# Transformer layer: two gated FFNs around a sparse-attention and retention mixer

A Trainium2 kernel in Tile, and a series of changes to it. Each change is traced through the code, then its result is given.

The kernel runs one layer over 1024 tokens of width 1024, keeping the residual stream transposed in `hT` as eight blocks of 128 partitions. The operands of the main projections are split into a high and a low `F32R` part, and each pair of blocks is multiplied by three TensorE matmuls accumulated in PSUM. `out_seven` computes an output projection as seven block products instead of eight, chunk by chunk: `fetch` loads blocks into a list of free SBUF slots, `ops` forms sums on GpSimd and splits them on ScalarE, VectorE and GpSimd, and `post` gathers products in `acc` or adds them to `hT` through `residual`. `squares` accumulates the squared residual for the next norm, whose generator `then` is advanced between the last products. The framework orders engines and DMAs from the tiles each instruction reads and writes, and reuses a slot only after all accesses to its previous tile.

## The kernel

This version passes the check below. Parts that the changes do not touch are left out, as marked.

~~~python
import itertools
import math
from contextlib import ExitStack
import numpy as np
import concourse.bass as bass
import concourse.tile as tile
from concourse import mybir
F32 = mybir.dt.float32
F32R = mybir.dt.float32r
AF = mybir.ActivationFunctionType
ALU = mybir.AluOpType
AX = mybir.AxisListType
PSUM = bass.MemoryType.PSUM
DRAM = bass.MemoryType.DRAM
P = 128
T = 1024
D = 1024
KD = D // P
NT = T // P
H2 = 512
F = 2816
NF = F // P
EPS = 1e-6
LAG = 500
REG1 = 4
WF = (4, 4)
WM = (3, 3)
LB = 2
RB = 2
FN = "po"
PG = (9, 8, 0)
MN = 0
BW = 6
BP = 5
RI = 1
RG = 2
RK = 2
XC = 5
W0 = 4
KS = 1
W1 = 1
SD = 1
CH = (4, 4, 3)
SPN = 4
SLOTS = ("u0h", "u0l", "raw", "raw", "raw", "raw", "u1h", "u1l")
PREF = ("raw", "u0h", "u0l", "u1h", "u1l")
REG2 = 2
NS = 3
HP = None
TD = 1
PD = 1
SUBP = 1
PN = 0
PB = ((0, 1), (1, 1), (0, 2), (1, 2), (0, 0), (1, 0))
NL = 2
LATE = 3
FILL = ((6, 5, 4), (6, 5, 3, 2, 1, 0), (6, 5, 4, 3, 2, 1), (7, 6, 5, 4, 3))
SL = 300
PL = 1
X1, X2 = 2, 4
NPT = 3
def drain(*gens):
    for g in gens:
        for _ in g:
            pass
def weave(main, fill, n):
    done = 0
    for i, _ in enumerate(main, 1):
        while done < i * n:
            next(fill, None)
            done += 1
def f32(ap):
    return ap.bitcast(F32)
class Layer:
    def __init__(self, ctx, tc, ins, out):
        self.ctx, self.tc, self.nc, self.I, self.out = ctx, tc, tc.nc, ins, out
    def setup(self):
        nc, I = self.nc, self.I
        const = self.ctx.enter_context(self.tc.tile_pool(name="const", bufs=1))
        self.const = const
        self.ident = const.tile([P, P], F32, name="ident")
        nc.sync.dma_start(self.ident, I["k_ident"])
        self.ones = const.tile([P, P], F32, name="ones")
        nc.vector.memset(self.ones, 1.0)
        self.eps = const.tile([P, 1], F32, name="eps")
        nc.vector.memset(self.eps, EPS)
        self.cols = const.tile([P, 104], F32, name="cols")
        self.silu_c = const.tile([P, KD], F32, name="silu_c")
        self.mod = const.tile([P, 72], F32, name="mod")
        self.ab = const.tile([P, 9, KD], F32, name="ab")
    def columns(self, pool, ps):
        nc, I = self.nc, self.I
        rows = pool.tile([P, P], F32, name="ada_acc", bufs=1)
        nc.scalar.dma_start(rows[80:88, :], I["c"].rearrange("o (j p) -> (o j) p", p=P))
        nc.scalar.dma_start(rows[0:72, :], I["ada_b"].rearrange("o (j p) -> (o j) p", p=P))
        nc.scalar.dma_start(rows[72:80, :], I["norm1_w"].rearrange("o (j p) -> (o j) p", p=P))
        pt = ps.tile([P, H2], F32, name="po")
        nc.tensor.transpose(pt[:, :88], rows[:88, :], self.ident[:88, :88])
        nc.vector.tensor_copy(self.cols[:, :88], pt[:, :88])
        nc.scalar.activation(self.silu_c, self.cols[:, 80:88], AF.Silu)
    def more_columns(self, ps):
        nc = self.nc
        rows = self.tmp.tile([P, P], F32, name="t1", bufs=2)
        for i, n in enumerate(("norm2_w", "norm3_w")):
            nc.sync.dma_start(rows[8 * i:8 * i + 8, :], self.I[n].rearrange("o (j p) -> (o j) p", p=P))
        pt = ps.tile([P, H2], F32, name="po")
        nc.tensor.transpose(pt[:, :16], rows[:16, :], self.ident[:16, :16])
        nc.vector.tensor_copy(self.cols[:, 80:96], pt[:, :16])
    def scale_pair(self, e, pool, ps):
        nc = self.nc
        w = pool.tile([P, KD, 2 * P], F32, name="fw", bufs=4)
# ... lines 112 to 114 left out
        acc = self.tmp.tile([P, 2 * P], F32, name="t2", bufs=2)
# ... lines 116 to 121 left out
        pm = ps.tile([P, H2], F32, name="pm")
# ... lines 123 to 128 left out
    def shift(self, pool):
        nc = self.nc
        acc = None
        for k in range(0, KD, 2):
            w = pool.tile([P, 2, D], F32, name="fw", bufs=4)
# ... lines 134 to 141 left out
    def ada(self, j, pool, ps):
        nc = self.nc
        acc = pool.tile([P, D], F32, name="ada_acc", bufs=1)
        for k in range(KD):
            w = self.W.tile([P, D], F32, name="raw", bufs=self.wr)
# ... lines 147 to 152 left out
        m = pool.tile([P, KD], F32, name="ada_m", bufs=2)
        for g in range(2):
            pm = ps.tile([P, 4, P], F32, name="po")
# ... lines 156 to 159 left out
    def ada_end(self, j, pm):
        nc = self.nc
        m = self.mod[:, 8 * j:8 * j + 8]
        nc.vector.tensor_add(m, pm[:, 0:KD], self.cols[:, 8 * j:8 * j + 8])
        i, kind = divmod(j, 3)
        if kind == 1:
            nc.vector.scalar_tensor_tensor(self.ab[:, j, :], m, 1.0, self.cols[:, 72 + 8 * i:80 + 8 * i],
                                           op0=ALU.add, op1=ALU.mult)
        elif kind == 2:
            nc.vector.tensor_scalar(self.ab[:, j, :], m, 1.0 if i == 1 else 0.5, None, op0=ALU.mult)
    def load_x(self, pool, ps, hf, state, xb, junk):
        nc = self.nc
        sq = pool.tile([P, 4], F32, name="x_sq", bufs=2)
# ... lines 173 to 179 left out
        for t, x in enumerate(xs, 4 * hf):
            nc.scalar.activation(junk, x.rearrange("p (a b) -> p a b", a=2), AF.Square, accum_out=sq[:, t - 4 * hf:t - 4 * hf + 1])
            for g in range(2):
                p = ps.tile([P, 4, P], F32, name="po")
                for i in range(4):
                    nc.tensor.transpose(p[:, i, :], x[:, (4 * g + i) * P:(4 * g + i + 1) * P], self.ident)
                eng = nc.scalar.copy if g or hf else nc.vector.tensor_copy
                eng(self.hAll[:, 4 * g:4 * g + 4, t * P:(t + 1) * P], p)
    def squares(self, d, hf, pool, state):
        nc = self.nc
        h = self.hT[d][:, hf * H2:(hf + 1) * H2]
        if hf not in state:
            state[hf] = pool.tile([P, H2], F32, name="sqacc", bufs=2)
            nc.scalar.activation(state[hf], h, AF.Square)
        else:
            q = self.tmp.tile([P, H2], F32, name="t1", bufs=2)
            nc.scalar.activation(q, h, AF.Square)
            (nc.vector if d == (3 if hf else 7) else nc.gpsimd).tensor_add(state[hf], state[hf], q)
    def rstd_cols(self, hf, pool, sums, state):
        nc = self.nc
        if ("x", hf) in state:
            sums = state.pop(("x", hf))
        else:
            for i in range(4):
                nc.tensor.matmul(sums[:, i:i + 1], state[hf][:, i * P:(i + 1) * P], self.ones[:, 0:1],
                                 start=True, stop=True)
        r = pool.tile([P, 4], F32, name="rstd", bufs=2)
        nc.scalar.activation(r, sums[:, 0:4], AF.Sqrt, bias=self.eps, scale=1.0 / D)
        nc.vector.reciprocal(r, r)
        return r
    def norm(self, i, hf, u, pool, state):
        ps = self.psA.tile([P, 2, H2], F32, name="s")
        with self.tc.high_priority():
            bc = self.norm_bc(hf, pool, ps[:, 0, :], ps[:, 1, :], state)
        u.append(self.half(hf))
        for d in range(KD):
            yield
            self.norm_u(i, hf, u, d, bc)
    def norm_bc(self, hf, pool, sums, bc, state):
        nc = self.nc
        r = self.rstd_cols(hf, pool, sums, state)
        dg = self.tmp.tile([P, 4, P], F32, name="tn", bufs=2)
        nc.vector.tensor_mul(dg, self.ident[:, None, :].to_broadcast([P, 4, P]), r[:, :, None].to_broadcast([P, 4, P]))
        nc.tensor.matmul(bc, self.ones, dg.rearrange("p j q -> p (j q)"), start=True, stop=True)
        return bc
    def norm_u(self, i, hf, u, d, bc, shift=True, pool_lo=2):
# ... lines 226 to 229 left out
        t = self.tmp.tile([P, H2], F32, name="tn", bufs=2)
# ... lines 231 to 239 left out
        else:
            t2 = self.tmp.tile([P, H2], F32, name="tg", bufs=2)
            nc.gpsimd.tensor_scalar(t2, t, b, 1.0, op0=ALU.add, op1=ALU.mult)
            nc.gpsimd.tensor_sub(ul, t2, f32(uh))
    def split(self, raw, shape):
        nc = self.nc
        w = self.W.tile([P, 2] + shape[1:], F32R, name="wp", bufs=self.wb)
        hi, lo = w[:, 0], w[:, 1]
        with self.tc.high_priority():
            nc.scalar.copy(hi, raw)
            self.sub.tensor_sub(lo, raw, f32(hi))
        return hi, lo
    def open_W(self, name, bufs, raws):
        self.wb, self.wr = bufs, raws
        self.c_w = ExitStack()
        self.W = self.pool(self.c_w, name)
    def weights(self, src, shape):
        raw = self.W.tile(shape, F32, name="raw", bufs=self.wr)
        i = self.nc.sync.dma_start(raw, src)
        if self.after is not None:
            self.tc.add_manual_dep(i.ins if hasattr(i, "ins") else i, self.after, mybir.DependencyInfo(
                mybir.DependencyClass.Sync, mybir.DependencyReason.DATA), reason="order")
        return self.split(raw, shape)
    def mm3(self, ps, pairs):
        nc = self.nc
        n = len(pairs)
        for k, ((wh, wl), (mh, ml)) in enumerate(pairs):
            for q, (a, b) in enumerate(((wh, mh), (wh, ml), (wl, mh))):
                nc.tensor.matmul(ps, a, b, start=k == 0 and q == 0, stop=k == n - 1 and q == 2)
    def mm_u(self, ps, w, u, hf):
        self.mm3(ps, [((w[0][:, k, :], w[1][:, k, :]), (u[hf][0][:, k, :], u[hf][1][:, k, :])) for k in range(KD)])
    def combine(self, u, pool, us, first):
        nc = self.nc
        T2, T3, T4 = [tuple(pool.tile([P, 4, H2], F32R, name="t%d%s" % (i, x)) for x in "hl") for i in (2, 3, 4)]
        t1 = first.tile([P, 4, H2], F32, name="t1f")
        def quarter(eng, r, c, d, t):
            eng.tensor_add(t, f32(u[c][0][:, 4 * r + d, :]), f32(u[c][1][:, 4 * r + d, :]))
            return t
        def put(dst, d, t):
            nc.scalar.copy(dst[0][:, d, :], t)
            nc.vector.tensor_sub(dst[1][:, d, :], t, f32(dst[0][:, d, :]))
        for d in range(4):
            x = [self.tmp.tile([P, H2], F32, name=t, bufs=2) for t in ("t2", "tn", "tg")]
# ... lines 283 to 297 left out
    def wset(self, src, ca, cb, pool):
        nc = self.nc
        raw = []
        for c in (ca, cb):
            raw.append(self.W.tile([P, KD, P], F32, name="raw", bufs=self.wr))
            nc.sync.dma_start(raw[-1], src[:, :, c:c + P])
        a, b = raw
        def put(t):
            n = t.shape[1]
            w = self.W.tile([P, 2, n, P], F32R, name="wp", bufs=self.wb)
            with self.tc.high_priority():
                nc.scalar.copy(w[:, 0], t)
                nc.vector.tensor_sub(w[:, 1], t, f32(w[:, 0]))
            return [(w[:, 0, k:k + 4], w[:, 1, k:k + 4]) for k in range(0, n, 4)]
        a1, a2 = put(a)
        s = pool.tile([P, KD, P], F32, name="S", bufs=2)
        r = pool.tile([P, KD, P], F32, name="S", bufs=2)
# ... lines 315 to 323 left out
    def wset_n(self, src, ca, cb, pool):
        nc = self.nc
        n = 2 * P
        def load(r, c):
            t = self.W.tile([P, 4, n], F32, name="raw", bufs=self.wr)
            nc.sync.dma_start(t, src[:, 4 * r:4 * r + 4, c:c + n])
            return t
        def put(t):
            w = self.W.tile([P, 2, 4, n], F32R, name="wp", bufs=self.wb)
            with self.tc.high_priority():
                nc.scalar.copy(w[:, 0], t)
                nc.vector.tensor_sub(w[:, 1], t, f32(w[:, 0]))
            return w[:, 0], w[:, 1]
        b1, b2, a1, a2 = load(0, cb), load(1, cb), load(0, ca), load(1, ca)
        s1, s2 = [pool.tile([P, 4, n], F32, name="S", bufs=2) for _ in range(2)]
# ... lines 339 to 349 left out
    def seven(self, prod, sink):
        nc = self.nc
        def tmp(tag):
            return self.tmp.tile([P, H2], F32, name=tag, bufs=2)
        def one(i):
            return prod(self.psO.tile([P, H2], F32, name="po"), i)
# ... lines 356 to 385 left out
    def set_t(self, src, ca, cb, us, pool, sink):
        ws = self.wset(src, ca, cb, pool)
        def prod(ps, i):
            w, u = ws[i - 1], us[i - 1]
            self.mm3(ps, [((w[0][:, k, :], w[1][:, k, :]), (u[0][:, k, :], u[1][:, k, :])) for k in range(4)])
            return ps
        yield from self.seven(prod, sink)
# ... lines 393 to 396 left out
            def prod(ps, i, j=j):
                (wh, wl), (uh, ul) = ws[i], us[i - 1]
                for x in range(2):
                    e = slice((2 * j + x) * P, (2 * j + x + 1) * P)
                    self.mm3(ps[:, 2 * x * P:2 * (x + 1) * P], [((uh[:, k, e], ul[:, k, e]), (wh[:, k, :], wl[:, k, :]))
                                                                for k in range(4)])
                return ps
# ... lines 404 to 424 left out
    def ffn(self, i, w_in, w_out, u, state, reg, first=None, norms=(), then=iter(()), side=()):
# ... lines 426 to 428 left out
        def load(f):
            return [self.weights(wi[:, :, o + f * P:o + (f + 1) * P], [P, KD, P]) for o in (0, F)]
        def gated(pp, hf, f, bias=None):
            sa = self.tmp.tile([P, H2], F32, name="t1", bufs=2)
            if bias is None:
                nc.scalar.activation(sa, pp[0], AF.Silu)
                nc.vector.tensor_mul(sa, sa, pp[1])
            else:
                nc.scalar.activation(sa, pp[0], AF.Silu, bias=bias[:, 0:1])
                nc.vector.scalar_tensor_tensor(sa, pp[1], bias[:, 1:2], sa, op0=ALU.add, op1=ALU.mult)
            nc.sync.dma_start(self.d_g[f, :, hf * H2:(hf + 1) * H2], sa)
        def blocks(gen, pps, ws):
            for d in range(KD):
                next(gen, None)
                for pp, wab in zip(pps, ws):
                    for p, (wh, wl) in zip(pp, wab):
                        for q, (l, r) in enumerate(((wh, u[0][0]), (wh, u[0][1]), (wl, u[0][0]))):
                            nc.tensor.matmul(p, l[:, d, :], r[:, d, :], start=d == 0 and q == 0,
                                             stop=d == KD - 1 and q == 2)
        def plain(wab, hf, f):
            pp = self.psA.tile([P, 2, H2], F32, name="s")
            for x in range(2):
                self.mm_u(pp[:, x, :], wab[x], u, hf)
            gated([pp[:, 0, :], pp[:, 1, :]], hf, f)
        c_s = ExitStack()
        def seven():
            for d in range(KD):
                nc.sync.dma_start(self.d_h[d], self.hT[d])
            self.c_h.close()
            pool = self.pool(c_s, "seven%d" % i, "right")
            us = []
            comb = self.combine(u, pool, us, pool)
            next(comb)
            return pool, us, comb
        fs = range(2)
        if first is not None:
# ... lines 465 to 469 left out
            pps = [self.psA.tile([P, 2, H2], F32, name="s") for f in fs]
# ... lines 471 to 473 left out
            p1 = [self.psO.tile([P, H2], F32, name="po") for x in range(2)]
# ... lines 475 to 479 left out
            pb = self.psO.tile([P, 4, P], F32, name="po")
# ... lines 481 to 485 left out
            rows = self.tmp.tile([P, 4, P], F32, name="t1", bufs=2)
# ... lines 487 to 489 left out
            bias = self.normp.tile([P, 4], F32, name="bias")
            nc.vector.tensor_reduce(bias, pb[:, :, 0:2], axis=AX.X, op=ALU.add)
            hp.__exit__(None, None, None)
            p2 = [self.psO.tile([P, H2], F32, name="po")]
# ... lines 494 to 497 left out
            p2.append(self.psO.tile([P, H2], F32, name="po"))
# ... lines 499 to 502 left out
        else:
# ... lines 504 to 506 left out
            pps = [[self.psO.tile([P, H2], F32, name="po") for x in range(2)] for f in fs]
# ... lines 508 to 519 left out
        for f in range(reg, NF):
            self.hidden(wi, f, us, pool)
            if side and (f - reg) % 2 == SD:
                side.pop(0)()
        c_s.close()
        self.open_h("hT_%d" % i)
        c_a = ExitStack()
        pool = self.pool(c_a, "acc%d" % i, "right")
        acc = {q: pool.tile([P, 4, H2], F32, name="acc%d" % q) for q in (1, 6, 7, 5)}
        acc = {q: [a[:, d, :] for d in range(4)] for q, a in acc.items()}
        slots = []
        for x in SLOTS:
            if x == "raw":
                t = self.W.tile([P, 2, H2], F32, name=x, bufs=self.wr)
            else:
                t = self.big.tile([P, KD, H2], F32, name=x)
            slots += [(x, t[:, k, :]) for k in range(2 if x == "raw" else KD)]
        self.out_seven(i, CH, lambda f: w_out[0, f * P:(f + 1) * P, :], lambda f: self.d_g[f], slots, acc, True, state, then)
        c_a.close()
    def out_seven(self, i, chunks, wsrc, gsrc, free, acc, load_h, state, then, have=None):
        nc = self.nc
        o, prs = 0, []
        for m in chunks:
            prs.append([(o + k, o + m + k) for k in range(m)])
            o += 2 * m
        chunks = prs
        have = have or {}
        todo = []
        for c, prs in enumerate(chunks):
            for names in (("a1", "b11"), ("a2", "b21"), ("b1", "b2", "s1", "b12"), ("b22",)):
                for k, (f1, f2) in enumerate(prs):
                    for n in names:
                        f = f2 if n in ("a2", "b2", "b21", "b22") else f1
                        if n == "s1":
                            src = None
                        elif len(n) == 2:
                            e = 0 if n[0] == "a" else 1
                            src = wsrc(f)[:, e * H2:(e + 1) * H2]
                        else:
                            e = int(n[2]) - 1
                            src = gsrc(f)[:, e * H2:(e + 1) * H2] if (c, k, n) not in have else None
                        todo.append(((c, k, n), src))
                if load_h and c == 0 and names[0] == "a2":
                    todo += [("h", (d, 0)) for d in range(4)]
            if load_h and c == 0:
                todo += [("h", (d, 0)) for d in range(4, 8)] + [("h", (d, 1)) for d in range(8)]
        def fetch():
            while todo and free:
                key, src = todo.pop(0)
                if key == "h":
                    d, hf = src
                    nc.sync.dma_start(self.hT[d][:, hf * H2:(hf + 1) * H2], self.d_h[d, :, hf * H2:(hf + 1) * H2])
                    continue
                if key in have:
                    continue
                take(key)
                if src is not None:
                    nc.sync.dma_start(have[key][1], src)
        def take(key):
            x = 0
            if key[0] == len(chunks) - 1:
                late = key[2] in ("a2", "b22")
                x = min(range(len(free)), key=lambda x: (free[x][0].startswith("u0") == late, x))
            have[key] = free.pop(x)
        unit = [0]
        def ops(c, k, q):
            g = lambda n: have[c, k, n][1]
            drop = lambda n: free.append(have.pop((c, k, n)))
            ren = lambda a, b: have.__setitem__((c, k, b), have.pop((c, k, a)))
            pool = nc.gpsimd
            if q == 5:
                pool.tensor_add(g("s1"), g("b1"), g("b2"))
                pool.tensor_sub(g("b11"), g("b12"), g("b11"))
                ren("b11", "t1")
            elif q == 7:
                pool.tensor_sub(g("b1"), g("a1"), g("b1"))
                ren("b1", "s3")
                pool.tensor_sub(g("b12"), g("b22"), g("b12"))
                ren("b12", "t3")
            elif q == 6:
                pool.tensor_sub(g("s1"), g("s1"), g("a1"))
                ren("s1", "s2")
                pool.tensor_sub(g("t1"), g("b22"), g("t1"))
                ren("t1", "t2")
                drop("a1")
            n = {1: ("a1", "b11"), 2: ("a2", "b21"), 3: ("s4", "b22"), 4: ("b2", "t4"), 5: ("s1", "t1"),
                 6: ("s2", "t2"), 7: ("s3", "t3")}[q]
            w = self.W.tile([P, 2, 2, H2], F32R, name="wp", bufs=self.wb)
            u = unit[0]
            unit[0] += 1
            res = []
            for x in range(2):
                nc.scalar.copy(w[:, x, 0], g(n[x]))
                eng = pool if u % SPN == SPN - 1 and x == 0 else nc.vector
                eng.tensor_sub(w[:, x, 1], g(n[x]), f32(w[:, x, 0]))
                res.append((w[:, x, 0], w[:, x, 1]))
            if q == 6:
                pool.tensor_sub(g("b21"), g("b21"), g("t2"))
                ren("b21", "t4")
                pool.tensor_sub(g("a2"), g("a2"), g("s2"))
                ren("a2", "s4")
            if q in (3, 4, 6, 7):
                for x in n:
                    drop(x)
            return res
        def res(r, hf, d, x, end=False):
            self.residual(i, 4 * r + d, hf, x)
            if end:
                self.squares(4 * r + d, hf, self.normp, state)
        def post(q, d, p, c, last):
            A = {x: acc[x][d] for x in acc}
            if q in (2, 3, 4):
                res(q == 4, q == 3, d, p, last)
                return
            if q == 6 and q not in A:
                A[6] = p
            elif c == 0:
                nc.scalar.copy(A[q], p)
            else:
                nc.vector.tensor_add(A[q], A[q], p)
            if not last:
                return
            if q == 1:
                res(0, 0, d, A[1])
            elif q == 6:
                (nc.gpsimd if 6 in acc else nc.vector).tensor_add(A[1], A[1], A[6])
                t = self.tmp.tile([P, H2], F32, name="t2", bufs=2)
                nc.gpsimd.tensor_add(t, A[7], A[1])
                res(1, 0, d, t)
                nc.gpsimd.tensor_add(A[5], A[5], A[1])
                res(0, 1, d, A[5])
                nc.gpsimd.tensor_add(A[7], A[7], A[5])
                res(1, 1, d, A[7], True)
        fetch()
        for c, prs in enumerate(chunks):
            last = c == len(chunks) - 1
            m = len(prs)
            for j, q in enumerate((1, 2, 5, 7, 6, 4, 3)):
                if (len(chunks) - 1 - c + j) % 2 == 0:
                    po = [self.psO.tile([P, H2], F32, name="po") for _ in range(4)]
                else:
                    po = [self.psA.tile([P, 2, H2], F32, name="s") for _ in range(2)]
                    po = [p[:, x, :] for p in po for x in range(2)]
                def mm(d, k, s, t):
                    e = slice(d * P, (d + 1) * P)
                    for z, (l, r) in enumerate(((s[0], t[0]), (s[0], t[1]), (s[1], t[0]))):
                        nc.tensor.matmul(po[d], l[:, e], r, start=k == 0 and z == 0, stop=k == m - 1 and z == 2)
                if q == 3 and last and m <= self.wb:
                    xs = [ops(c, k, q) for k in range(m)]
                    for d in range(4):
                        for k in range(m):
                            mm(d, k, *xs[k])
                        post(q, d, po[d], c, last)
                        next(then, None)
                        next(then, None)
                    continue
                for k in range(m):
# ... lines 677 to 680 left out
                for d in range(4):
                    post(q, d, po[d], c, last)
                if last and q == 4:
                    next(then, None)
    def residual(self, i, d, hf, po):
        h = self.hT[d][:, hf * H2:(hf + 1) * H2]
        self.nc.vector.scalar_tensor_tensor(h, po, self.ab[:, 3 * i + 2, d:d + 1], h, op0=ALU.mult, op1=ALU.add)
    def projN(self, parts, u, evac, kg, norms=()):
        nc = self.nc
        n = sum(b - a for a, b in parts)
        ws = []
        for k0 in range(0, KD, kg):
            kn = min(kg, KD - k0)
            raw = self.W.tile([P, kn, n], F32, name="raw", bufs=self.wr)
# ... lines 695 to 700 left out
        if norms:
            pos = [self.psO.tile([P, H2], F32, name="po") for t in range(4)]
# ... lines 703 to 713 left out
        for t in range(4 if norms else 0, NT):
            hf, o = divmod(t, 4)
            e = slice(o * P, (o + 1) * P)
            po = self.psO.tile([P, H2], F32, name="po")
# ... lines 718 to 720 left out
    def compress(self, keep, pool):
        nc = self.nc
        self.kch = keep.tile([P, 2, 64], F32R, name="kch")
        self.kcl = keep.tile([P, 64], F32R, name="kcl")
        self.v2c = keep.tile([P, 2, 2, P], F32R, name="v2c")
        nc.gpsimd.memset(f32(self.v2c), 0.0)
        for b, n in enumerate("kv"):
            kst = pool.tile([P, 2, T], F32, name="kst", bufs=1)
# ... lines 729 to 731 left out
            w1 = pool.tile([P, 16, P], F32, name="w1", bufs=2)
            nc.sync.dma_start(w1, self.I["cmp_%s_w1" % n][0].rearrange("(o p) n -> p o n", p=P))
            w2 = pool.tile([P, 64], F32, name="w2", bufs=2)
            nc.sync.dma_start(w2, self.I["cmp_%s_w2" % n][0])
            pe = pool.tile([16, P], F32, name="pe", bufs=1)
            nc.sync.dma_start(pe, self.I["cmp_%s_pe" % n][0].rearrange("(o s) d -> o (s d)", s=2))
            pp = self.psR.tile([P, H2], F32, name="pt")
            nc.tensor.transpose(pp[:, 0:16], pe, self.ident[:16, :16])
            peT = pool.tile([P, 16], F32, name="peT", bufs=2)
            nc.vector.tensor_copy(peT, pp[:, 0:16])
            acc = pool.tile([P, P], F32, name="pea", bufs=1)
# ... lines 743 to 745 left out
            pb = self.psR.tile([P, H2], F32, name="pt")
            nc.tensor.matmul(pb[:, 0:1], acc, self.ones[:, 0:1], start=True, stop=True)
            yield
            bias = pool.tile([P, 1], F32, name="peb", bufs=2)
            nc.vector.tensor_copy(bias, pb[:, 0:1])
            ph = self.psR.tile([P, H2], F32, name="pt")
# ... lines 752 to 755 left out
            hid = pool.tile([P, 2, 64], F32, name="hid", bufs=2)
# ... lines 757 to 759 left out
            pc = self.psR.tile([P, H2], F32, name="pt")
# ... lines 761 to 777 left out
    def ret_core(self, r, pool):
        nc, I = self.nc, self.I
        rc = {}
        for n, shape, src in (("dec", [P, 2, 2, P], I["k_dec"][:, 2 * r:2 * r + 2]), ("qdec", [P, 2, P], I["k_qdec"][:, 2 * r:2 * r + 2]),
                              ("kdec", [P, 4], I["k_kdec"][:, 4 * r:4 * r + 4]), ("cdec", [P, 2], I["k_cdec"][:, 2 * r:2 * r + 2])):
            rc[n] = pool.tile(shape, F32, name="rc_" + n)
            nc.sync.dma_start(rc[n], src)
        state = pool.tile([P, 2, 64], F32, name="state", bufs=2)
        xs = []
        for c in range(NT):
            qk = pool.tile([P, 8, 64], F32, name="rqk", bufs=2)
            nc.sync.dma_start(qk.rearrange("p h x -> p (h x)"), self.d_rn[r, 1, c])
            v = pool.tile([P, 4, 64], F32, name="rv", bufs=2)
            nc.sync.dma_start(v.rearrange("p h x -> p (h x)"), self.d_rn[r, 0, c, :, 0:256])
            cs = pool.tile([P, 2, 64], F32, name="rcs", bufs=2)
            nc.sync.dma_start(cs, I["k_cs"][c])
            t2 = pool.tile([P, 8, 64], F32, name="rb", bufs=1)
# ... lines 795 to 799 left out
            kd = pool.tile([P, 4, 64], F32, name="rkd", bufs=RK)
            nc.gpsimd.tensor_mul(kd, qk[:, 4:8, :], rc["kdec"][:, :, None].to_broadcast([P, 4, 64]))
            pt = self.psR.tile([P, 4, P], F32, name="pt")
            for j in range(4):
                nc.tensor.transpose(pt[:, j, :], qk[:, 2 * j:2 * j + 2, :].rearrange("p h x -> p (h x)"), self.ident)
            qT = pool.tile([P, 2, P], F32, name="qT", bufs=RB)
            kT = pool.tile([P, 2, P], F32, name="kT", bufs=RB)
# ... lines 807 to 809 left out
            pi = self.psR.tile([P, 2, H2], F32, name="pi")
# ... lines 811 to 814 left out
            inn = pool.tile([P, 2, 2, P], F32, name="inn", bufs=RI)
            nc.vector.tensor_mul(inn, pi[:, :, 0:2 * P].rearrange("p y (j i) -> p y j i", j=2), rc["dec"])
            yield
            po = self.psR.tile([P, 2, H2], F32, name="po")
# ... lines 819 to 825 left out
            if c < NT - 1:
# ... lines 827 to 830 left out
                new = pool.tile([P, 2, 64], F32, name="state", bufs=2)
# ... lines 832 to 839 left out
            mu = pool.tile([P, 4], F32, name="mu", bufs=2)
            nc.vector.tensor_reduce(mu.rearrange("p (j y) -> p j y", j=2), o4, axis=AX.X, op=ALU.add, negate=True)
            nc.vector.tensor_scalar(mu, mu, 1.0 / 64, None, op0=ALU.mult)
            x = pool.tile([P, 4, 64], F32, name="xc", bufs=XC)
            nc.vector.tensor_add(x.rearrange("p (j y) d -> p j y d", j=2), o4,
                                 mu.rearrange("p (j y) -> p j y", j=2)[:, :, :, None].to_broadcast([P, 2, 2, 64]))
            sq = pool.tile([P, 4, 64], F32, name="sq", bufs=1)
            nc.gpsimd.tensor_mul(sq, x, x)
            if c % 4 == 0:
                var = pool.tile([P, 4, 4], F32, name="var", bufs=2)
# ... lines 850 to 856 left out
            s = self.psR.tile([P, 2, H2], F32, name="po")
            for i, x in enumerate(xs):
                g = pool.tile([P, 256], F32, name="rg", bufs=RG)
# ... lines 860 to 865 left out
            for j in range(2):
                o = pool.tile([P, H2], F32, name="rb", bufs=1)
# ... lines 868 to 871 left out
    def first_proj(self, u, norms):
        nc = self.nc
        def evac(t, po):
            if t == 0:
                self.gates = self.keep.tile([P, NT, 24], F32, name="gates")
            o = self.tmp.tile([P, H2], F32, name="t1", bufs=2)
            nc.scalar.copy(o[:, 0:256], po[:, 0:256])
            nc.sync.dma_start(self.d_va[t], o[:, 0:256])
            nc.vector.tensor_copy(self.gates[:, t, :], po[:, 256:280])
# ... lines 881 to 884 left out
    def plain_t(self, c0, u, dst):
        w = self.weights(self.w_in[:, :, c0:c0 + P], [P, KD, P])
        for hf in range(2):
            po = self.psO.tile([P, H2], F32, name="po")
            self.mm_u(po, w, u, hf)
            o = self.tmp.tile([P, H2], F32, name="t1", bufs=2)
            self.nc.scalar.copy(o, po)
            self.nc.sync.dma_start(dst[:, hf * H2:(hf + 1) * H2], o)
    def stage(self):
        return self.W.tile([P, 2, H2], F32, name="raw", bufs=self.wr)
    def keys(self, pool):
        nc = self.nc
        self.Kh = [pool.tile([P, 2, T], F32R, name="Kh%d" % b) for b in range(2)]
        self.Kl = [pool.tile([P, T], F32R, name="Kl%d" % b) for b in range(2)]
# ... lines 899 to 911 left out
    def values(self, pool, stage):
        nc = self.nc
        self.V2 = []
        for x, n in enumerate("hl"):
            a = stage().rearrange("p a b -> p (a b)").rearrange("p (t c) -> p t c", t=4)
            nc.sync.dma_start(a, self.d_va[4 * x:4 * x + 4].rearrange("t p c -> p t c"))
            v2 = pool.tile([P, 4, 2, 2, P], F32R, name="t2" + n)
# ... lines 919 to 923 left out
    def queries(self, p, pool, stage):
        nc = self.nc
        src = self.d_q[p].rearrange("(j d) t -> d j t", j=2)
        Q = self.Q[p] = pool.tile([P, 2, T], F32R, name="t3" + "hl"[p % 2])
# ... lines 928 to 948 left out
    def attention(self, pool, sp, stage, psS, psT, psO, fill):
        nc = self.nc
        room = [self.big.tile([P, 4, T], F32, name="u0" + x) for x in "hl"]
        room = [t[:, k, :] for t in room for k in range(4)]
        mk = {}
        for n, w in (("mw", 6 * P), ("mc", H2)):
            mk[n] = sp.tile([P, w], F32, name="S", bufs=2)
            nc.sync.dma_start(mk[n], self.I["k_" + n])
        for p in range(4):
            g = p // 2
            for i in range(NT - 1, -1, -1):
# ... lines 960 to 970 left out
                mx = pool.tile([P, 2, 5], F32, name="mx", bufs=4)
                sm = pool.tile([P, 2, 3], F32, name="sm", bufs=4)
                pc = pool.tile([P, 2, 64], F32, name="pc", bufs=BW // 2 + 1)
                Ps, Pw = [], []
                for j in range(2):
                    h = 2 * p + j
                    P2 = (self.tmp.tile([P, W], F32, name=("tn", "tg")[j], bufs=2) if late else room[0][:, :W], pool.tile([P, ww], F32, name="pw", bufs=BW))
# ... lines 978 to 980 left out
                    for b, (a, k0, kn) in enumerate(zip(P2, (0, w0), (W, ww))):
                        n1 = kn if kn <= H2 else (kn // 2 + P - 1) // P * P
                        for x, (c0, c1) in enumerate(((0, n1), (n1, kn))):
# ... lines 984 to 986 left out
                            s = psS.tile([P, H2], F32, name="s")
# ... lines 988 to 1024 left out
                ot = psO.tile([P, 2 * P], F32, name="ot")
                for gi, grp in enumerate(groups):
                    pt = psT.tile([P, H2], F32, name="pt")
# ... lines 1028 to 1036 left out
                    hi = pool.tile([P, n], F32R, name="ph", bufs=BP)
                    lo = pool.tile([P, n], F32R, name="pl", bufs=BP)
                    if gi % PG[0] == PG[1] and i >= PG[2]:
                        pf = self.tmp.tile([P, H2], F32, name="tn", bufs=2)
# ... lines 1041 to 1057 left out
                if i % 4 == 3:
                    o32 = self.tmp.tile([P, H2], F32, name="t1", bufs=2)
                th = self.tmp.tile([64, 2 * P], F32, name="t2", bufs=2)
# ... lines 1061 to 1064 left out
                if i % 4 == 0:
# ... lines 1066 to 1069 left out
                    if i:
                        drain(fill)
                        onsa = [self.big.tile([P, 4, T], F32R, name="u0" + x) for x in "hl"]
# ... lines 1073 to 1075 left out
    def load_split(self, src, o, k, a):
        nc = self.nc
        nc.sync.dma_start(a, src)
        nc.scalar.copy(o[0][:, k, :], a)
        nc.gpsimd.tensor_sub(o[1][:, k, :], a, f32(o[0][:, k, :]))
    def ret_up(self, sp, stage, ps):
        nc = self.nc
        o = [self.big.tile([P, 4, T], F32R, name="u1" + x) for x in "hl"]
# ... lines 1084 to 1087 left out
        for d0 in range(0, KD, 2):
            w = sp.tile([P, 2, 2, 4, P], F32R, name="t4l")
            for x in range(2):
                raw = self.tmp.tile([P, 4, P], F32, name="tn", bufs=2)
# ... lines 1092 to 1094 left out
            for x in range(2):
                for hf in range(2):
                    s = slice(hf * H2, (hf + 1) * H2)
                    po = ps.tile([P, H2], F32, name=FN)
                    with self.tc.high_priority(-LAG):
                        self.mm3(po, [((w[:, x, 0, k, :], w[:, x, 1, k, :]), (o[0][:, k, s], o[1][:, k, s])) for k in range(4)])
                    a = self.tmp.tile([P, H2], F32, name="tg", bufs=2)
# ... lines 1102 to 1105 left out
    def merge(self, onsa, mix, pool):
        nc = self.nc
        wn = self.I["w_nsa_up"][0].rearrange("(k p) n -> p k n", p=P)
        for d in range(KD):
            w = self.weights(wn[:, :, d * P:(d + 1) * P], [P, 4, P])
            for hf in range(2):
                s = slice(hf * H2, (hf + 1) * H2)
                a = self.tmp.tile([P, H2], F32, name="tn", bufs=2)
                nc.sync.dma_start(a, self.d_gab[d, :, s])
                b = pool.tile([P, H2], F32, name="ga", bufs=2)
                nc.sync.dma_start(b, self.d_gab[KD + d, :, s])
                po = self.psO.tile([P, H2], F32, name="po")
                self.mm3(po, [((w[0][:, k, :], w[1][:, k, :]), (onsa[0][:, k, s], onsa[1][:, k, s])) for k in range(4)])
                nc.vector.tensor_mul(a, a, po)
                nc.gpsimd.tensor_add(mix[hf][:, d, :], a, b)
            self.tc.keep_in_program_order(nc.sync.dma_start(self.hT[d], self.d_h[d]))
    def project_out(self, mix, state, then):
        places = [self.big.tile([P, KD, H2], F32, name=n) for n in ("u1h", "u1l", "u0h", "u0l")]
        places = [[t[:, k, :] for k in range(KD)] for t in places]
        free = [("u1", t) for p in places[:2] for t in p] + [("u0", t) for t in places[2][:4]]
        acc = {5: places[2][4:], 1: places[3][:4], 7: places[3][4:]}
        have = {(0, k % 4, "b%d%d" % (k // 4 + 1, hf + 1)): ("mix", mix[hf][:, k, :]) for k in range(KD) for hf in range(2)}
        self.out_seven(1, (4,), lambda f: self.I["w_out"][0, f * P:(f + 1) * P, :], None, free, acc, False, state, then, have)
    def finish(self, pool, ps, state):
        nc = self.nc
        w = pool.tile([P, D], F32, name="raw", bufs=self.wr)
        nc.sync.dma_start(w, self.I["final_norm_w"].partition_broadcast(P))
        for hf in range(2):
            r = self.rstd_cols(hf, pool, self.psA.tile([P, 2, H2], F32, name="s")[:, 0, :], state)
            for j in range(4):
                t = 4 * hf + j
                o = pool.tile([P, D], F32, name="raw", bufs=self.wr)
                for g in range(2):
                    p = ps.tile([P, 4, P], F32, name="po")
                    for i in range(4):
                        nc.tensor.transpose(p[:, i, :], self.hT[4 * g + i][:, t * P:(t + 1) * P], self.ident)
                    e = slice(g * H2, (g + 1) * H2)
                    nc.vector.scalar_tensor_tensor(o[:, e], p.rearrange("p a b -> p (a b)"), r[:, j:j + 1], w[:, e],
                                                   op0=ALU.mult, op1=ALU.mult)
                nc.sync.dma_start(self.out[0, t * P:(t + 1) * P, :], o)
    def run(self, stage=9):
# ... lines 1147 to 1151 left out
        def pool(ctx, name, side="left"):
            return ctx.enter_context(tc.tile_pool(name=name, bufs=1, side=side, reuse_waits="tile"))
        def psum(ctx, name, bufs):
            return ctx.enter_context(tc.tile_pool(name=name, bufs=bufs, space=PSUM, reuse_waits="tile"))
        self.pool = pool
        ctx = self.ctx
        dram = ctx.enter_context(tc.tile_pool(name="spill", bufs=1, space=DRAM))
        self.d_h = dram.tile([KD, P, T], F32, name="d_h")
        self.d_gab = dram.tile([2 * KD, P, T], F32, name="d_gab")
        self.d_ret = dram.tile([4, P, T], F32, name="d_ret")
        self.d_on = dram.tile([3, P, T], F32, name="d_on")
        self.d_c = dram.tile([2, P, T], F32, name="d_c")
        self.d_k = dram.tile([2, P, T], F32, name="d_k")
        self.d_q = dram.tile([4, P, T], F32, name="d_q")
        self.d_va = dram.tile([NT, P, 256], F32, name="d_va")
        self.d_rn = dram.tile([2, 2, NT, P, 512], F32, name="d_rn")
        self.d_g = dram.tile([NF, P, T], F32, name="d_g")
# ... lines 1169 to 1174 left out
        def half(hf):
            return tuple(big.tile([P, KD, H2], F32R, name="u%d%s" % (hf, x)) for x in "hl")
        self.half = half
        c_ps = ExitStack()
        def open_psum():
            self.psA = psum(c_ps, "psA", 2)
            self.psO = psum(c_ps, "psO", 4)
# ... lines 1182 to 1186 left out
        def open_h(name):
            self.c_h = ExitStack()
            self.hAll = pool(self.c_h, name, "right").tile([P, KD, T], F32, name="hT")
            self.hT = [self.hAll[:, d, :] for d in range(KD)]
# ... lines 1191 to 1193 left out
        def first():
# ... lines 1195 to 1200 left out
            xb = [big.tile([P, 4, D], F32, name="u1%s" % x) for x in "hl"]
# ... lines 1202 to 1208 left out
            bcs = [self.normp.tile([P, H2], F32, name="bcs%d" % hf) for hf in range(2)]
            bc = self.norm_bc(0, self.normp, None, ps.tile([P, H2], F32, name="bc"), state)
# ... lines 1211 to 1219 left out
            for d in range(KD):
# ... lines 1221 to 1224 left out
                if d == X2:
                    bc = self.norm_bc(1, self.normp, None, ps.tile([P, H2], F32, name="bc"), state)
# ... lines 1227 to 1236 left out
            bhl = self.normp.tile([P, KD, 2], F32R, name="bhl")
            with tc.high_priority():
                pm = self.psO.tile([P, H2], F32, name="po")
# ... lines 1240 to 1263 left out
        def open_mixer():
# ... lines 1265 to 1269 left out
            self.valid = self.keep.tile([P, 1], F32, name="valid")
# ... lines 1271 to 1274 left out
        norm = self.norm(1, 1, u1, self.normp, state)
        def second():
            yield from norm
            yield from open_mixer()
# ... lines 1279 to 1293 left out
        def to(dst):
            def sink(n, hf, t):
                nc.sync.dma_start(dst[n][:, hf * H2:(hf + 1) * H2], t)
            return sink
        def to_gate(d):
            def sink(n, hf, t):
                nc.scalar.activation(t, t, AF.Sigmoid)
                nc.sync.dma_start(self.d_gab[d + (KD if n == "b" else 0), :, hf * H2:(hf + 1) * H2], t)
            return sink
        def to_ret(r, kind):
            if kind == 0:
                w = sp.tile([P, 256], F32, name="rw", bufs=1)
                nc.sync.dma_start(w, self.I["ret_norm_w"][0, 256 * r:256 * r + 256].partition_broadcast(P))
            def sink(n, t0, t):
                if kind == 0 and n == "b":
                    nc.scalar.activation(t, t, AF.Silu)
                    nc.gpsimd.tensor_mul(t, t, w[:, None, :].to_broadcast([P, 2, 256]))
                o = 256 if n == "b" else 0
                nc.sync.dma_start(self.d_rn[r, kind, t0:t0 + 2, :, o:o + 256].rearrange("t p c -> p t c"), t)
            return sink
        def sets_ret(r):
            c = 256 * r
            yield from self.set_n(self.w_in, 2328 + c, 2840 + c, us, sp, to_ret(r, 0))
            yield from self.set_n(self.w_in, 1304 + c, 1816 + c, us, sp, to_ret(r, 1))
        def sets():
            yield from self.set_t(self.w_in, 768, 1024, us, sp, to({"a": self.d_k[0], "b": self.d_k[1]}))
            for p in (0, 2):
                yield from self.set_t(self.w_in, p * P, (p + 1) * P, us, sp, to({"a": self.d_q[p], "b": self.d_q[p + 1]}))
            for d in range(KD):
                if d == KD - KS:
                    yield "late"
                yield from self.set_t(self.w_in, 3352 + d * P, 4376 + d * P, us, sp, to_gate(d))
# ... lines 1326 to 1340 left out
        c_ps.close()
        c_a = ExitStack()
        psT, psS, psO = psum(c_a, "psT", NPT), psum(c_a, "psS", NS), psum(c_a, "psOT", 1)
        psF = psum(c_a, "psF", 1) if FN == "po" else psT if FN == "pt" else psS
# ... lines 1345 to 1348 left out
        def stage():
            return sp.tile([P, 2, H2], F32, name="t4h")
# ... lines 1351 to 1357 left out
        c_x, c_m = ExitStack(), ExitStack()
        self.normp = pool(c_m, "norm2", "right")
        open_h("hT2")
        mp = pool(c_x, "mix", "right")
        mix = [mp.tile([P, KD, H2], F32, name="mix%d" % hf) for hf in range(2)]
        with ExitStack() as c1:
            self.merge(onsa, mix, pool(c1, "gab", "right"))
        state = {}
        u = []
        then = self.norm(2, 0, u, self.normp, state) if stage != 2 else iter(())
        self.project_out(mix, state, then)
        if stage == 2:
# ... lines 1370 to 1372 left out
            return
        norms = (then, self.norm(2, 1, u, self.normp, dict(state)))
        state = {}
        c_x.close()
        self.ffn(2, self.I["ffn2_w_in"], self.I["ffn2_w_out"], u, state, REG2, norms=norms)
# ... lines 1378 to 1380 left out
_INS = ["x", "c", "ada_w", "ada_b", "norm1_w", "ffn1_w_in", "ffn1_w_out", "norm2_w", "w_in",
        "cmp_k_pe", "cmp_k_w1", "cmp_k_w2", "cmp_v_pe", "cmp_v_w1", "cmp_v_w2", "ret_norm_w",
        "w_nsa_up", "w_ret_up", "w_out", "norm3_w", "ffn2_w_in", "ffn2_w_out", "final_norm_w"]
def constants():
    f = np.float32
# ... lines 1386 to 1389 left out
    cos, sin = np.cos(ang).astype(f), np.sin(ang).astype(f)
    tok = lambda a: np.ascontiguousarray(a.reshape(NT, P, -1).transpose(1, 0, 2))
    lg = np.log(1.0 - 2.0 ** (-5.0 - np.arange(8, dtype=np.float64)))
    dec = np.where(p[None, :] >= p[:, None], np.exp(-lg[:, None, None] * (p[:, None] + 1.0)), 0.0) / 8
# ... lines 1394 to 1412 left out
def kernel(**inputs):
# ... lines 1414 to 1418 left out
    args = {n: nc.dram_tensor(n, a.shape, mybir.dt.from_np(a.dtype), kind="ExternalInput").ap()
            for n, a in arrays.items()}
    out = nc.dram_tensor("out_0_dram", (1, T, D), F32, kind="ExternalOutput").ap()
# ... lines 1422 to 1426 left out
~~~

## The check

Each version is built for the chip and then run in the instruction-level simulator with its race detector on. The run must end, and the outputs must be finite and agree with the reference within bounds. A version can fail by a data race (a PSUM bank conflict among them), a semaphore race, a deadlock, NaN or inf, wrong values, a read of memory that it has not written, or a refusal by the build. The simulator fills memory that was never written with NaN and refuses most reads of bytes that still belong to an earlier tile. Tile gives a tile its slot at its first write; tiles of one tag take their slots in the order in which the code first writes them, while other ready work may be reordered; a deadlock over slots is found when the kernel is built.

## Change 1, to the kernel above

~~~diff
--- before.py
+++ after.py
@@ -40,8 +40,10 @@
 KS = 1
 W1 = 1
 SD = 1
-CH = (4, 4, 3)
+CH = (4, 3, 4)
 SPN = 4
+HQ = (6, 4)
+SQ = 4
 SLOTS = ("u0h", "u0l", "raw", "raw", "raw", "raw", "u1h", "u1l")
 PREF = ("raw", "u0h", "u0l", "u1h", "u1l")
 REG2 = 2
@@ -84,6 +86,7 @@
         nc.vector.memset(self.ones, 1.0)
         self.eps = const.tile([P, 1], F32, name="eps")
         nc.vector.memset(self.eps, EPS)
+        self.junk = const.tile([P, 1], F32, name="junk")
         self.cols = const.tile([P, 104], F32, name="cols")
         self.silu_c = const.tile([P, KD], F32, name="silu_c")
         self.mod = const.tile([P, 72], F32, name="mod")
@@ -194,7 +197,7 @@
         else:
             q = self.tmp.tile([P, H2], F32, name="t1", bufs=2)
             nc.scalar.activation(q, h, AF.Square)
-            (nc.vector if d == (3 if hf else 7) else nc.gpsimd).tensor_add(state[hf], state[hf], q)
+            (nc.vector if d == 3 or hf == 0 and d > SQ else nc.gpsimd).tensor_add(state[hf], state[hf], q)
     def rstd_cols(self, hf, pool, sums, state):
         nc = self.nc
         if ("x", hf) in state:
@@ -546,7 +549,10 @@
         have = have or {}
         todo = []
         for c, prs in enumerate(chunks):
-            for names in (("a1", "b11"), ("a2", "b21"), ("b1", "b2", "s1", "b12"), ("b22",)):
+            groups = [("a1", "b11"), ("a2", "b21"), ("b1", "b2", "s1", "b12"), ("b22",)]
+            if c == len(chunks) - 1:
+                groups.append(groups.pop(1))
+            for names in groups:
                 for k, (f1, f2) in enumerate(prs):
                     for n in names:
                         f = f2 if n in ("a2", "b2", "b21", "b22") else f1
@@ -581,7 +587,7 @@
                 late = key[2] in ("a2", "b22")
                 x = min(range(len(free)), key=lambda x: (free[x][0].startswith("u0") == late, x))
             have[key] = free.pop(x)
-        unit = [0]
+        unit, done = [0], []
         def ops(c, k, q):
             g = lambda n: have[c, k, n][1]
             drop = lambda n: free.append(have.pop((c, k, n)))
@@ -613,12 +619,15 @@
                 eng = pool if u % SPN == SPN - 1 and x == 0 else nc.vector
                 eng.tensor_sub(w[:, x, 1], g(n[x]), f32(w[:, x, 0]))
                 res.append((w[:, x, 0], w[:, x, 1]))
-            if q == 6:
+            done.append((c, k, q))
+            if q in (2, 6) and (c, k, 8 - q) in done:
                 pool.tensor_sub(g("b21"), g("b21"), g("t2"))
                 ren("b21", "t4")
                 pool.tensor_sub(g("a2"), g("a2"), g("s2"))
                 ren("a2", "s4")
-            if q in (3, 4, 6, 7):
+                drop("s2")
+                drop("t2")
+            if q in (3, 4, 7):
                 for x in n:
                     drop(x)
             return res
@@ -639,22 +648,27 @@
                 nc.vector.tensor_add(A[q], A[q], p)
             if not last:
                 return
+            w = A[6 if 6 in A else 1]
             if q == 1:
                 res(0, 0, d, A[1])
-            elif q == 6:
-                (nc.gpsimd if 6 in acc else nc.vector).tensor_add(A[1], A[1], A[6])
-                t = self.tmp.tile([P, H2], F32, name="t2", bufs=2)
-                nc.gpsimd.tensor_add(t, A[7], A[1])
-                res(1, 0, d, t)
-                nc.gpsimd.tensor_add(A[5], A[5], A[1])
-                res(0, 1, d, A[5])
+                if 6 in A:
+                    nc.gpsimd.tensor_add(w, w, A[1])
+            elif q == 7:
+                nc.gpsimd.tensor_add(A[5], A[5], w)
+                nc.gpsimd.tensor_add(w, w, A[7])
                 nc.gpsimd.tensor_add(A[7], A[7], A[5])
-                res(1, 1, d, A[7], True)
+                res(1, 0, d, w)
+        def second(d):
+            A = {x: acc[x][d] for x in acc}
+            nc.gpsimd.tensor_add(A[7], A[7], A[1])
+            res(1, 1, d, A[7])
+            nc.gpsimd.tensor_add(A[5], A[5], A[1])
+            res(0, 1, d, A[5])
         fetch()
         for c, prs in enumerate(chunks):
             last = c == len(chunks) - 1
             m = len(prs)
-            for j, q in enumerate((1, 2, 5, 7, 6, 4, 3)):
+            for j, q in enumerate((1, 5, 7, 6, 2, 4, 3) if last else (1, 2, 5, 7, 6, 4, 3)):
                 if (len(chunks) - 1 - c + j) % 2 == 0:
                     po = [self.psO.tile([P, H2], F32, name="po") for _ in range(4)]
                 else:
@@ -678,10 +692,18 @@
                     fetch()
                     for d in range(4):
                         mm(d, k, *x)
-                for d in range(4):
-                    post(q, d, po[d], c, last)
+                with self.tc.high_priority() if last and q in HQ else ExitStack():
+                    for d in range(4):
+                        post(q, d, po[d], c, last)
+                if last and q == 2:
+                    nc.scalar.activation(self.junk, self.eps, AF.Sqrt)
                 if last and q == 4:
                     next(then, None)
+                    for d in range(4, KD):
+                        self.squares(d, 1, self.normp, state)
+                elif last and q == 6:
+                    for d in range(4):
+                        second(d)
     def residual(self, i, d, hf, po):
         h = self.hT[d][:, hf * H2:(hf + 1) * H2]
         self.nc.vector.scalar_tensor_tensor(h, po, self.ab[:, 3 * i + 2, d:d + 1], h, op0=ALU.mult, op1=ALU.add)
~~~

The change reorders the last chunk's products in `out_seven`, moving the output sums into the `post` branches and a new `second`, and shifts some `squares` additions to `nc.vector`. Two things are to be checked: whether the last chunk's product 6 enters the sums for `res(1, 0)`, `A[5]` and `A[7]` exactly once, and whether `s2` and `t2` keep their slots until products 2 and 6 have both used them.

In the feed-forward calls `acc` has keys 1, 6, 7 and 5, and the last chunk is `c` = 2 with the order 1, 5, 7, 6, 2, 4, 3. At product 1, `w` is `A[6]`, holding product 6 of chunks 0 and 1, and `nc.gpsimd.tensor_add(w, w, A[1])` adds product 1. Product 7 adds `w` to `A[5]`, `A[7]` to `w` and `A[5]` to `A[7]`, then calls `res(1, 0, d, w)`. Only afterwards does product 6 of chunk 2 go into `A[6]`, which nothing reads again. `second` then adds `A[1]`, still product 1. So `A[5]` and `A[7]` carry product 1 twice and the last product 6 not at all, and `res(1, 0)` lacks it too. In `project_out`, `A[6] = p` sits in a local dict that is thrown away, and `second` adds `A[1]`, by then the sum of products 1 and 7, in its place.

In the last chunk product 6 finds `(c, k, 2)` absent from `done` and keeps `s2` and `t2`. Product 2 subtracts them from `a2` and `b21`, then drops them once. The slots hold, but three of the four output quarters receive wrong sums.

Verdict: it gives wrong values.

Result: the version gave wrong values.

~~~text
output 0 (1, 1024, 1024): relative error 1.388e+00 (under 2e-2 is asked for); farthest at (0, 39, 805): -248.2338104248047 for 126.41028594970703
~~~

## Change 2, to the kernel above

This one passes the check and is taken as given; a later change starts from it.

~~~diff
--- before.py
+++ after.py
@@ -40,8 +40,10 @@
 KS = 1
 W1 = 1
 SD = 1
-CH = (4, 4, 3)
+CH = (4, 3, 4)
 SPN = 4
+HQ = (6, 4)
+SQ = 4
 SLOTS = ("u0h", "u0l", "raw", "raw", "raw", "raw", "u1h", "u1l")
 PREF = ("raw", "u0h", "u0l", "u1h", "u1l")
 REG2 = 2
@@ -84,6 +86,7 @@
         nc.vector.memset(self.ones, 1.0)
         self.eps = const.tile([P, 1], F32, name="eps")
         nc.vector.memset(self.eps, EPS)
+        self.junk = const.tile([P, 1], F32, name="junk")
         self.cols = const.tile([P, 104], F32, name="cols")
         self.silu_c = const.tile([P, KD], F32, name="silu_c")
         self.mod = const.tile([P, 72], F32, name="mod")
@@ -546,7 +549,10 @@
         have = have or {}
         todo = []
         for c, prs in enumerate(chunks):
-            for names in (("a1", "b11"), ("a2", "b21"), ("b1", "b2", "s1", "b12"), ("b22",)):
+            groups = [("a1", "b11"), ("a2", "b21"), ("b1", "b2", "s1", "b12"), ("b22",)]
+            if c == len(chunks) - 1:
+                groups.append(groups.pop(1))
+            for names in groups:
                 for k, (f1, f2) in enumerate(prs):
                     for n in names:
                         f = f2 if n in ("a2", "b2", "b21", "b22") else f1
@@ -581,7 +587,7 @@
                 late = key[2] in ("a2", "b22")
                 x = min(range(len(free)), key=lambda x: (free[x][0].startswith("u0") == late, x))
             have[key] = free.pop(x)
-        unit = [0]
+        unit, done = [0], []
         def ops(c, k, q):
             g = lambda n: have[c, k, n][1]
             drop = lambda n: free.append(have.pop((c, k, n)))
@@ -613,12 +619,15 @@
                 eng = pool if u % SPN == SPN - 1 and x == 0 else nc.vector
                 eng.tensor_sub(w[:, x, 1], g(n[x]), f32(w[:, x, 0]))
                 res.append((w[:, x, 0], w[:, x, 1]))
-            if q == 6:
+            done.append((c, k, q))
+            if q in (2, 6) and (c, k, 8 - q) in done:
                 pool.tensor_sub(g("b21"), g("b21"), g("t2"))
                 ren("b21", "t4")
                 pool.tensor_sub(g("a2"), g("a2"), g("s2"))
                 ren("a2", "s4")
-            if q in (3, 4, 6, 7):
+                drop("s2")
+                drop("t2")
+            if q in (3, 4, 7):
                 for x in n:
                     drop(x)
             return res
@@ -631,30 +640,37 @@
             if q in (2, 3, 4):
                 res(q == 4, q == 3, d, p, last)
                 return
-            if q == 6 and q not in A:
-                A[6] = p
-            elif c == 0:
+            if q == 6 and last:
+                res(1, 0, d, p)
+                nc.scalar.copy(A[1], p)
+                return
+            if c == 0:
                 nc.scalar.copy(A[q], p)
             else:
                 nc.vector.tensor_add(A[q], A[q], p)
             if not last:
                 return
+            w = A[6 if 6 in A else 1]
             if q == 1:
                 res(0, 0, d, A[1])
-            elif q == 6:
-                (nc.gpsimd if 6 in acc else nc.vector).tensor_add(A[1], A[1], A[6])
-                t = self.tmp.tile([P, H2], F32, name="t2", bufs=2)
-                nc.gpsimd.tensor_add(t, A[7], A[1])
-                res(1, 0, d, t)
-                nc.gpsimd.tensor_add(A[5], A[5], A[1])
-                res(0, 1, d, A[5])
+                if 6 in A:
+                    nc.gpsimd.tensor_add(w, w, A[1])
+            elif q == 7:
+                nc.gpsimd.tensor_add(A[5], A[5], w)
+                nc.gpsimd.tensor_add(w, w, A[7])
                 nc.gpsimd.tensor_add(A[7], A[7], A[5])
-                res(1, 1, d, A[7], True)
+                res(1, 0, d, w)
+        def second(d):
+            A = {x: acc[x][d] for x in acc}
+            nc.gpsimd.tensor_add(A[7], A[7], A[1])
+            res(1, 1, d, A[7])
+            nc.gpsimd.tensor_add(A[5], A[5], A[1])
+            res(0, 1, d, A[5])
         fetch()
         for c, prs in enumerate(chunks):
             last = c == len(chunks) - 1
             m = len(prs)
-            for j, q in enumerate((1, 2, 5, 7, 6, 4, 3)):
+            for j, q in enumerate((1, 5, 7, 6, 2, 4, 3) if last else (1, 2, 5, 7, 6, 4, 3)):
                 if (len(chunks) - 1 - c + j) % 2 == 0:
                     po = [self.psO.tile([P, H2], F32, name="po") for _ in range(4)]
                 else:
@@ -678,10 +694,18 @@
                     fetch()
                     for d in range(4):
                         mm(d, k, *x)
-                for d in range(4):
-                    post(q, d, po[d], c, last)
+                with self.tc.high_priority() if last and q in HQ else ExitStack():
+                    for d in range(4):
+                        post(q, d, po[d], c, last)
+                if last and q == 2:
+                    nc.scalar.activation(self.junk, self.eps, AF.Sqrt)
                 if last and q == 4:
                     next(then, None)
+                    for d in range(4, KD):
+                        self.squares(d, 1, self.normp, state)
+                elif last and q == 6:
+                    for d in range(4):
+                        second(d)
     def residual(self, i, d, hf, po):
         h = self.hT[d][:, hf * H2:(hf + 1) * H2]
         self.nc.vector.scalar_tensor_tensor(h, po, self.ab[:, 3 * i + 2, d:d + 1], h, op0=ALU.mult, op1=ALU.add)
~~~

## Change 3, on top of change 2

This one passes the check and is taken as given; later changes start from it.

~~~diff
--- before.py
+++ after.py
@@ -197,7 +197,7 @@
         else:
             q = self.tmp.tile([P, H2], F32, name="t1", bufs=2)
             nc.scalar.activation(q, h, AF.Square)
-            (nc.vector if d == (3 if hf else 7) else nc.gpsimd).tensor_add(state[hf], state[hf], q)
+            (nc.vector if d == 3 or hf == 0 and d > SQ else nc.gpsimd).tensor_add(state[hf], state[hf], q)
     def rstd_cols(self, hf, pool, sums, state):
         nc = self.nc
         if ("x", hf) in state:
~~~

## Change 4, on top of change 3

~~~diff
--- before.py
+++ after.py
@@ -42,6 +42,7 @@
 SD = 1
 CH = (4, 3, 4)
 SPN = 4
+H1 = "b1"
 HQ = (6, 4)
 SQ = 4
 SLOTS = ("u0h", "u0l", "raw", "raw", "raw", "raw", "u1h", "u1l")
@@ -537,9 +538,9 @@
             else:
                 t = self.big.tile([P, KD, H2], F32, name=x)
             slots += [(x, t[:, k, :]) for k in range(2 if x == "raw" else KD)]
-        self.out_seven(i, CH, lambda f: w_out[0, f * P:(f + 1) * P, :], lambda f: self.d_g[f], slots, acc, True, state, then)
+        self.out_seven(i, CH, lambda f: w_out[0, f * P:(f + 1) * P, :], lambda f: self.d_g[f], slots, acc, state, then)
         c_a.close()
-    def out_seven(self, i, chunks, wsrc, gsrc, free, acc, load_h, state, then, have=None):
+    def out_seven(self, i, chunks, wsrc, gsrc, free, acc, state, then, have=None):
         nc = self.nc
         o, prs = 0, []
         for m in chunks:
@@ -556,18 +557,15 @@
                 for k, (f1, f2) in enumerate(prs):
                     for n in names:
                         f = f2 if n in ("a2", "b2", "b21", "b22") else f1
-                        if n == "s1":
+                        if n == "s1" or (c, k, n) in have:
                             src = None
-                        elif len(n) == 2:
-                            e = 0 if n[0] == "a" else 1
-                            src = wsrc(f)[:, e * H2:(e + 1) * H2]
                         else:
-                            e = int(n[2]) - 1
-                            src = gsrc(f)[:, e * H2:(e + 1) * H2] if (c, k, n) not in have else None
+                            e = int(n[2]) - 1 if len(n) == 3 else n[0] == "b"
+                            src = (gsrc if len(n) == 3 else wsrc)(f)[:, e * H2:(e + 1) * H2]
                         todo.append(((c, k, n), src))
-                if load_h and c == 0 and names[0] == "a2":
+                if c == 0 and names[0] == H1:
                     todo += [("h", (d, 0)) for d in range(4)]
-            if load_h and c == 0:
+            if c == 0:
                 todo += [("h", (d, 0)) for d in range(4, 8)] + [("h", (d, 1)) for d in range(8)]
         def fetch():
             while todo and free:
@@ -1142,14 +1140,24 @@
                 self.mm3(po, [((w[0][:, k, :], w[1][:, k, :]), (onsa[0][:, k, s], onsa[1][:, k, s])) for k in range(4)])
                 nc.vector.tensor_mul(a, a, po)
                 nc.gpsimd.tensor_add(mix[hf][:, d, :], a, b)
-            self.tc.keep_in_program_order(nc.sync.dma_start(self.hT[d], self.d_h[d]))
-    def project_out(self, mix, state, then):
-        places = [self.big.tile([P, KD, H2], F32, name=n) for n in ("u1h", "u1l", "u0h", "u0l")]
+    def load_out(self):
+        have = {}
+        places = [self.big.tile([P, KD, H2], F32, name="u1" + x) for x in "hl"]
+        for e in range(2):
+            for f in range(KD):
+                w = places[e][:, f, :]
+                self.nc.sync.dma_start(w, self.I["w_out"][0, f * P:(f + 1) * P, e * H2:(e + 1) * H2])
+                have[0, f % 4, "ab"[e] + "12"[f // 4]] = ("u1", w)
+        return have
+    def project_out(self, mix, have, state, then):
+        places = [self.big.tile([P, KD, H2], F32, name="u0" + x) for x in "hl"]
         places = [[t[:, k, :] for k in range(KD)] for t in places]
-        free = [("u1", t) for p in places[:2] for t in p] + [("u0", t) for t in places[2][:4]]
-        acc = {5: places[2][4:], 1: places[3][:4], 7: places[3][4:]}
-        have = {(0, k % 4, "b%d%d" % (k // 4 + 1, hf + 1)): ("mix", mix[hf][:, k, :]) for k in range(KD) for hf in range(2)}
-        self.out_seven(1, (4,), lambda f: self.I["w_out"][0, f * P:(f + 1) * P, :], None, free, acc, False, state, then, have)
+        free = [("u0", t) for t in places[0][:4]]
+        acc = {5: places[0][4:], 1: places[1][:4], 7: places[1][4:]}
+        for k in range(KD):
+            for hf in range(2):
+                have[0, k % 4, "b%d%d" % (k // 4 + 1, hf + 1)] = ("mix", mix[hf][:, k, :])
+        self.out_seven(1, (4,), None, None, free, acc, state, then, have)
     def finish(self, pool, ps, state):
         nc = self.nc
         w = pool.tile([P, D], F32, name="raw", bufs=self.wr)
@@ -1379,6 +1387,7 @@
         c_n.close()
         self.open_W("W3", *WF)
         open_psum()
+        have = self.load_out()
         c_x, c_m = ExitStack(), ExitStack()
         self.normp = pool(c_m, "norm2", "right")
         open_h("hT2")
@@ -1389,7 +1398,7 @@
         state = {}
         u = []
         then = self.norm(2, 0, u, self.normp, state) if stage != 2 else iter(())
-        self.project_out(mix, state, then)
+        self.project_out(mix, have, state, then)
         if stage == 2:
             self.finish(self.W, self.psO, state)
             for c in (c_x, self.c_h, c_m, self.c_w, c_ps):
~~~

The change loads `w_out` into `u1h` and `u1l` before `merge`, and leaves the loading of `hT` to `fetch` for every `out_seven` call, placed by `H1`. Two things are to be checked: whether `fetch`, which runs only while `free` has slots, issues each `hT` load before the first `residual` on that part, and whether `load_out` gives `have` the right block for every key `ops` reads.

In a feed-forward call `fetch` starts with 40 slots (five groups of eight), and chunk 0 needs 36. All sixteen `hT` loads therefore leave in the first `fetch()`. `project_out` starts with four slots, `places[0][:4]`. Its `todo` opens with `a1` and `b11`, all in `have`, then `b1`, `b2`, `s1` and `b12` for four `k`. Only the four `s1` keys take slots, and the fourth empties `free`, so `while todo and free` stops before the first `("h", (d, 0))`. Products 1 and 5 drop nothing; the first drop comes at product 7. But product 1's `post` runs `res(0, 0, d, A[1])`, and `residual` reads `hT[0][:, 0:512]`, which nothing has written since `open_h("hT2")`. Those bytes still belong to an earlier tile, and the read is refused there. A load issued at product 7 would also overwrite the sum that product 1 had put there.

`load_out` maps row block `f` to `k` = `f % 4`, digit `"12"[f // 4]` and letter `"ab"[e]`. That matches pairs (`k`, 4 + `k`) and the column halves, so every weight key holds its right block.

Verdict: it reads memory that it has not written, or goes out of bounds.

Result: the version read memory that it had not written, or went out of bounds.

~~~text
RuntimeError: Attempt to read data for sbuf tensor hT_14712 (id: 1664) accessed memory that's potentially conflicting with
  - t3l_12531 (line 949, 
~~~

## Change 5, on top of change 3

~~~diff
--- before.py
+++ after.py
@@ -42,6 +42,7 @@
 SD = 1
 CH = (4, 3, 4)
 SPN = 4
+H1 = "b1"
 HQ = (6, 4)
 SQ = 4
 SLOTS = ("u0h", "u0l", "raw", "raw", "raw", "raw", "u1h", "u1l")
@@ -537,9 +538,9 @@
             else:
                 t = self.big.tile([P, KD, H2], F32, name=x)
             slots += [(x, t[:, k, :]) for k in range(2 if x == "raw" else KD)]
-        self.out_seven(i, CH, lambda f: w_out[0, f * P:(f + 1) * P, :], lambda f: self.d_g[f], slots, acc, True, state, then)
+        self.out_seven(i, CH, lambda f: w_out[0, f * P:(f + 1) * P, :], lambda f: self.d_g[f], slots, acc, state, then)
         c_a.close()
-    def out_seven(self, i, chunks, wsrc, gsrc, free, acc, load_h, state, then, have=None):
+    def out_seven(self, i, chunks, wsrc, gsrc, free, acc, state, then, have=None):
         nc = self.nc
         o, prs = 0, []
         for m in chunks:
@@ -556,18 +557,15 @@
                 for k, (f1, f2) in enumerate(prs):
                     for n in names:
                         f = f2 if n in ("a2", "b2", "b21", "b22") else f1
-                        if n == "s1":
+                        if n == "s1" or (c, k, n) in have:
                             src = None
-                        elif len(n) == 2:
-                            e = 0 if n[0] == "a" else 1
-                            src = wsrc(f)[:, e * H2:(e + 1) * H2]
                         else:
-                            e = int(n[2]) - 1
-                            src = gsrc(f)[:, e * H2:(e + 1) * H2] if (c, k, n) not in have else None
+                            e = int(n[2]) - 1 if len(n) == 3 else n[0] == "b"
+                            src = (gsrc if len(n) == 3 else wsrc)(f)[:, e * H2:(e + 1) * H2]
                         todo.append(((c, k, n), src))
-                if load_h and c == 0 and names[0] == "a2":
+                if c == 0 and names[0] == (H1 if len(chunks) > 1 else "a1"):
                     todo += [("h", (d, 0)) for d in range(4)]
-            if load_h and c == 0:
+            if c == 0:
                 todo += [("h", (d, 0)) for d in range(4, 8)] + [("h", (d, 1)) for d in range(8)]
         def fetch():
             while todo and free:
@@ -1142,14 +1140,24 @@
                 self.mm3(po, [((w[0][:, k, :], w[1][:, k, :]), (onsa[0][:, k, s], onsa[1][:, k, s])) for k in range(4)])
                 nc.vector.tensor_mul(a, a, po)
                 nc.gpsimd.tensor_add(mix[hf][:, d, :], a, b)
-            self.tc.keep_in_program_order(nc.sync.dma_start(self.hT[d], self.d_h[d]))
-    def project_out(self, mix, state, then):
-        places = [self.big.tile([P, KD, H2], F32, name=n) for n in ("u1h", "u1l", "u0h", "u0l")]
+    def load_out(self):
+        have = {}
+        places = [self.big.tile([P, KD, H2], F32, name="u1" + x) for x in "hl"]
+        for e in range(2):
+            for f in range(KD):
+                w = places[e][:, f, :]
+                self.nc.sync.dma_start(w, self.I["w_out"][0, f * P:(f + 1) * P, e * H2:(e + 1) * H2])
+                have[0, f % 4, "ab"[e] + "12"[f // 4]] = ("u1", w)
+        return have
+    def project_out(self, mix, have, state, then):
+        places = [self.big.tile([P, KD, H2], F32, name="u0" + x) for x in "hl"]
         places = [[t[:, k, :] for k in range(KD)] for t in places]
-        free = [("u1", t) for p in places[:2] for t in p] + [("u0", t) for t in places[2][:4]]
-        acc = {5: places[2][4:], 1: places[3][:4], 7: places[3][4:]}
-        have = {(0, k % 4, "b%d%d" % (k // 4 + 1, hf + 1)): ("mix", mix[hf][:, k, :]) for k in range(KD) for hf in range(2)}
-        self.out_seven(1, (4,), lambda f: self.I["w_out"][0, f * P:(f + 1) * P, :], None, free, acc, False, state, then, have)
+        free = [("u0", t) for t in places[0][:4]]
+        acc = {5: places[0][4:], 1: places[1][:4], 7: places[1][4:]}
+        for k in range(KD):
+            for hf in range(2):
+                have[0, k % 4, "b%d%d" % (k // 4 + 1, hf + 1)] = ("mix", mix[hf][:, k, :])
+        self.out_seven(1, (4,), None, None, free, acc, state, then, have)
     def finish(self, pool, ps, state):
         nc = self.nc
         w = pool.tile([P, D], F32, name="raw", bufs=self.wr)
@@ -1379,6 +1387,7 @@
         c_n.close()
         self.open_W("W3", *WF)
         open_psum()
+        have = self.load_out()
         c_x, c_m = ExitStack(), ExitStack()
         self.normp = pool(c_m, "norm2", "right")
         open_h("hT2")
@@ -1389,7 +1398,7 @@
         state = {}
         u = []
         then = self.norm(2, 0, u, self.normp, state) if stage != 2 else iter(())
-        self.project_out(mix, state, then)
+        self.project_out(mix, have, state, then)
         if stage == 2:
             self.finish(self.W, self.psO, state)
             for c in (c_x, self.c_h, c_m, self.c_w, c_ps):
~~~

The change loads `w_out` into `u1h` and `u1l` before `merge`, and has `fetch` load `hT` in every `out_seven` call, at a point that depends on the chunk count. Two things are to be checked: whether each `hT` load is issued before the first `residual` on that part as `free` empties and refills, and whether `load_out` writes `u1h` and `u1l` only after their earlier tiles' last reads.

`project_out` gives `fetch` four slots. Its single chunk queues `a1` and `b11` first, eight keys already in `have`, then four `("h", (d, 0))`. These loads leave in the first `fetch()` with all four slots free, before product 1 runs `res(0, 0, d, A[1])` on those parts. The four `s1` keys then empty `free`. Product 5 has no residual. At product 7 the first `drop` of `s3` and `t3` refills `free` with two, and a `fetch()` in that product's `k` loop passes the remaining `b12`, `b22`, `a2` and `b21`, all still in `have`, and issues the other twelve loads. Product 7's `post`, with `res(1, 0, d, w)`, comes after that loop. In the feed-forward calls chunk 0 takes 36 of 40 slots, so all sixteen loads leave in the first `fetch()`.

`load_out` makes new `u1h` and `u1l` tiles; their first write is the `w_out` load. A tag's slot passes on only after every access to its previous tile, such as the `mm3` reads of `o` in `ret_up`. `merge` makes no `u1` tile, and by the same rule the weights remain until `ops` reads them.

Verdict: it passes the check.

Result: the version passed the check.
